# A change to a kernel

A Trainium2 kernel in Tile. Each change is traced through the code before it is run; then its result is given, and at the end why.

## The inputs

From the reference program:

~~~python
D_MODEL = 2048
BATCH = 1
SEQ = 512
DEPTH = 1
D_MIX = D_MODEL
GLA_HEADS = 4
GLA_DK = 64
GLA_DV = 128
GLA_GATE_RANK = 16
GLA_GATE_NORMALIZER = 16.0
HGRN_HEADS = 4
HGRN_DK = 128
HGRN_DV = 128
MLA_HEADS = 8
MLA_Q_RANK = 512
MLA_KV_RANK = 512
MLA_NOPE = 128
MLA_ROPE = 64
MLA_DV = 128
ROPE_THETA = 10000.0
D_FF = -(-8 * D_MODEL // (3 * 256)) * 256
CHUNK = 64
Q_BLOCK = 128
EPS = 1e-6
IN_SIZES = (
    GLA_HEADS * GLA_DK,
    GLA_HEADS * GLA_DK,
    GLA_HEADS * GLA_DV,
    GLA_GATE_RANK,
    GLA_HEADS * GLA_DV,
    HGRN_HEADS * HGRN_DK,
    HGRN_HEADS * HGRN_DK,
    HGRN_HEADS * HGRN_DV,
    HGRN_HEADS * HGRN_DV,
    MLA_Q_RANK,
    MLA_KV_RANK,
    MLA_ROPE,
)
D_IN = sum(IN_SIZES)
kernel_name = "hybrid_gla_hgrn2_mla_sandwich_trunk"
_first_inputs = setup_inputs
_narrow_inputs = setup_inputs
~~~

The reference program's inputs, by name, type and shape:

~~~text
x: float32 [1, 512, 2048]
positions: int32 [1, 512]
attn_pre_norm: float32 [1, 2048]
w_in: float32 [1, 2048, 4688]
gla_gate_w2: float32 [1, 16, 256]
gla_gate_b: float32 [1, 256]
gla_out_norm: float32 [1, 128]
hgrn_lb_logits: float32 [1, 512]
hgrn_out_norm: float32 [1, 128]
mla_q_norm: float32 [1, 512]
mla_wq_b: float32 [1, 512, 1536]
mla_kv_norm: float32 [1, 512]
mla_wkv_b: float32 [1, 512, 2048]
mla_out_norm: float32 [1, 1024]
w_out: float32 [1, 2048, 2048]
attn_post_norm: float32 [1, 2048]
ffn_pre_norm: float32 [1, 2048]
w_gate: float32 [1, 2048, 5632]
w_up: float32 [1, 2048, 5632]
w_down: float32 [1, 5632, 2048]
ffn_post_norm: float32 [1, 2048]
~~~

## The kernel

This version passes the check below. Parts that the changes do not touch are left out, as marked.

~~~python
from contextlib import ExitStack
import numpy as np
import concourse.bass as bass
import concourse.tile as tile
from concourse import mybir
F32 = mybir.dt.float32
F32R = mybir.dt.float32r
I32 = mybir.dt.int32
U8 = mybir.dt.uint8
AF = mybir.ActivationFunctionType
ALU = mybir.AluOpType
PSUM = bass.MemoryType.PSUM
P = 128
S = 512
D = 2048
KT = D // P
DFF = 5632
FT = DFF // P
EPS = 1e-6
NTT = S // P
# ... lines 21 to 26 stand in the diff
LEVELS = (64, 32, 16, 8, 4, 2, 1)
O_GQ, O_GK, O_GV, O_GLOW, O_GOUT = 0, 256, 512, 1024, 1040
O_HQ, O_HF, O_HI, O_HOUT = 1552, 2064, 2576, 3088
O_QC, O_KVC, O_KPE = 3600, 4112, 4624
C_PRE, C_POST, C_FFN = 0, 16, 32
C_MQ, C_MKV, C_MO = 48, 52, 56
C_GO, C_HO, C_LB, C_GB = 64, 65, 66, 70
C_INVF, C_SGN = 72, 73
NCC = 74
TWO_PI = 2.0 * np.pi
M23 = float(1.5 * 2 ** 23)
M34 = float(1.5 * 2 ** 34)
def _bits12(v):
    m, e = np.frexp(v)
    return float(np.ldexp(np.floor(m * 4096.0), e - 12))
CW1 = _bits12(TWO_PI)
CW2 = _bits12(TWO_PI - CW1)
CW3 = float(np.float32(TWO_PI - CW1 - CW2))
class Net:
# ... lines 46 to 51 left out
    def nm(self, s):
        self.uid += 1
        return f"{s}{self.uid}"
    def u(self, dt=F32):
        return self.U.tile([P, 512], dt, tag="u", name=self.nm("u"))
    def mx(self, dt=F32):
        return self.M.tile([P, 512], dt, tag="m", name=self.nm("m"))
    def sm(self, n=4, dt=F32):
        return self.C.tile([P, 8], dt, tag="small", name=self.nm("sm"), bufs=24)[:, :n]
    def acc(self):
        return self.PA.tile([P, 512], F32, tag="acc", name=self.nm("acc"))
    def aux(self):
        return self.PX.tile([P, 512], F32, tag="aux", name=self.nm("aux"))
    def hp(self, off=40000):
        return self.tc.high_priority(off)
    def wsplit(self, src, n=1024, pool=0):
        nc = self.nc
        with self.hp():
            st = self.R.tile([P, 1024], F32, tag="ws", name=self.nm("ws"), bufs=NWS)[:, :n]
            nc.sync.dma_start(st, src)
            h = self.R.tile([P, 1024], F32R, tag="wh", name=self.nm("wh"), bufs=NWH)[:, :n]
            nc.scalar.activation(h, st, AF.Copy)
            lo = self.R.tile([P, 1024], F32R, tag="wl", name=self.nm("wl"), bufs=NWL)[:, :n]
            d = n - pool
            nc.vector.tensor_tensor(lo[:, :d], st[:, :d], h[:, :d], op=ALU.subtract)
            if pool:
                nc.gpsimd.tensor_tensor(lo[:, d:], st[:, d:], h[:, d:], op=ALU.subtract)
        return h, lo
    def mm3(self, ps, ah, al, bh, bl, start, stop):
        mm = self.nc.tensor.matmul
        mm(ps, lhsT=ah, rhs=bh, start=start, stop=False)
        mm(ps, lhsT=ah, rhs=bl, start=False, stop=False)
        mm(ps, lhsT=al, rhs=bh, start=False, stop=stop)
    def split(self, src, hi=None, lo=None, alloc=None):
        alloc = alloc or self.u
        hi = alloc(F32R) if hi is None else hi
        lo = alloc(F32R) if lo is None else lo
        self.nc.scalar.activation(hi, src, AF.Copy)
        self.nc.vector.tensor_tensor(lo, src, hi, op=ALU.subtract)
        return hi, lo
    def gemm_fm(self, w, blk, xs, evac, ps=None):
        nk = len(xs)
        ps = ps or [self.acc(), self.acc()]
        for kc in range(nk // 4):
            wh, wl = self.wsplit(w[blk, kc])
            for k4 in range(4):
                k = kc * 4 + k4
                xh, xl = xs[k]
                for c in range(2):
                    sl = slice(k4 * 256 + c * P, k4 * 256 + (c + 1) * P)
# ... lines 102 to 105 left out
    def gemm_tm(self, w, blk, xs, evac):
        nk = len(xs)
        ps = [self.acc() for _ in range(NTT)]
        for kc in range(nk // 2):
            wh, wl = self.wsplit(w[blk, kc])
            for k2 in range(2):
                k = kc * 2 + k2
                xh, xl = xs[k]
                ws = slice(k2 * 512, (k2 + 1) * 512)
                for tt in range(NTT):
                    ts = slice(tt * P, (tt + 1) * P)
# ... lines 117 to 121 left out
    def rstd(self, ss, n, cols, eng=None):
        nc = self.nc
        eng = eng or nc.vector
        v = self.sm(cols)
        nc.vector.tensor_scalar(v, ss, 1.0 / n, EPS, op0=ALU.mult, op1=ALU.add)
        ii = self.sm(cols, I32)
        nc.vector.tensor_scalar(ii, v.bitcast(I32), 1, None, op0=ALU.logical_shift_right)
        y = self.sm(cols)
        nc.vector.tensor_scalar(y.bitcast(I32), ii, -1.0, 1597463007.0,
                                op0=ALU.mult, op1=ALU.add)
        w = self.sm(cols)
        eng.tensor_scalar(v, v, -0.5, None, op0=ALU.mult)
        for _ in range(3):
            eng.tensor_tensor(w, y, y, op=ALU.mult)
            eng.tensor_tensor(w, w, v, op=ALU.mult)
            if eng is nc.vector:
                eng.scalar_tensor_tensor(y, w, 1.5, y, op0=ALU.add, op1=ALU.mult)
            else:
                eng.tensor_scalar(w, w, 1.5, None, op0=ALU.add)
                eng.tensor_tensor(y, y, w, op=ALU.mult)
        return y
    def colsum(self, sqs, ps=None):
        ps = self.aux()[:, :NTT] if ps is None else ps
        for tt in range(NTT):
            for i, sq in enumerate(sqs):
                self.nc.tensor.matmul(ps[:, tt:tt + 1], lhsT=sq[:, tt * P:(tt + 1) * P],
                                      rhs=self.one, start=i == 0, stop=i == len(sqs) - 1)
        return ps
    def bcast(self, r):
        ps = self.aux()
        for tt in range(NTT):
            self.nc.tensor.matmul(ps[:, tt * P:(tt + 1) * P],
                                  lhsT=r[:, tt:tt + 1].broadcast_to([P, P]),
                                  rhs=self.ident, start=True, stop=True)
        return ps
    def colrms(self, sqs, n):
        return self.rstd(self.colsum(sqs), n, NTT)
    def run(self, ctx):
        tc, nc, t = self.tc, self.nc, self.t
        E = ctx.enter_context
        self.C = E(tc.tile_pool(name="cst", bufs=1))
        self.R = E(tc.tile_pool(name="ring", bufs=1))
        self.U = E(tc.tile_pool(name="uni", bufs=NU))
        self.PA = E(tc.tile_pool(name="pacc", bufs=4, space=PSUM))
        self.PX = E(tc.tile_pool(name="paux", bufs=4, space=PSUM))
        nc.scalar.preload_act_table_set("natural_log_exp_and_others")
        self.consts()
        with tc.tile_pool(name="mix", bufs=NMIX) as self.M:
            c = lambda shape, dt, name: self.M.tile(shape, dt, name=name, bufs=1)
            self.rmask = c([P, 512], F32, "rmask")
            self.causal = c([P, 640], F32, "causal")
            self.w2 = c([P, 256], F32, "w2")
            self.rbx = c([P, 512], F32, "rbx")
# ... lines 175 to 182 stand in the diff
        self.col = c([P, NCC], F32, "col")
        nc.scalar.dma_start(self.col, t["cols"])
        self.ident = c([P, P], F32, "ident")
        nc.scalar.dma_start(self.ident, t["ident"])
        self.one = c([P, 1], F32, "one")
        nc.gpsimd.memset(self.one, 1.0)
        self.lmask = c([P, 7 * 64], U8, "lmask")
    def g(self, i):
        return self.col[:, i:i + 1]
    def load_xk(self, k):
        nc, t = self.nc, self.t
        with self.hp():
            st = self.mx()
            nc.sync.dma_start(st, t["xT"][k])
            xh, xl = self.u(F32R), self.u(F32R)
            nc.scalar.activation(xh, st, AF.Copy, scale=self.g(C_PRE + k))
            nc.vector.scalar_tensor_tensor(xl, st, self.g(C_PRE + k), xh,
                                           op0=ALU.mult, op1=ALU.subtract)
            self.x.append((xh, xl))
        if k == 0:
            self.xss = st
            nc.scalar.activation(st, st, AF.Square)
        else:
            nc.scalar.activation(st, st, AF.Square)
            (nc.vector if k % 2 else nc.gpsimd).tensor_tensor(self.xss, self.xss, st, op=ALU.add)
    def first_blocks(self, w, evac):
        nc, t = self.nc, self.t
        self.x = []
        wz = self.mx(F32R)
        nc.vector.memset(wz.bitcast(F32), 0.0)
        wp = self.aux()
        for i in range(NWARM):
            nc.tensor.matmul(wp, lhsT=wz[:, :P], rhs=wz, start=True, stop=True)
        ps = [[self.acc(), self.acc()] for _ in range(2)]
        for kc in range(KT // 4):
            for b in range(2):
                if kc == 0 and b == 0:
                    self.load_xk(0)
                wh, wl = self.wsplit(w[b, kc])
# ... lines 222 to 227 left out
                for k4 in range(4):
                    k = kc * 4 + k4
                    xh, xl = self.x[k]
                    for c in range(2):
                        sl = slice(k4 * 256 + c * P, k4 * 256 + (c + 1) * P)
# ... lines 233 to 246 left out
    def mixer(self):
        nc, t = self.nc, self.t
        wf, wt = t["wf"], t["wt"]
        def scaled(dst, fn=None, mul=None):
            def ev(c, ps):
                o = self.u()
                dst.append(o)
                if mul is None:
                    nc.vector.tensor_tensor(o, ps, self.rbx, op=ALU.mult)
                else:
                    nc.vector.scalar_tensor_tensor(o, ps, mul, self.rbx,
                                                   op0=ALU.mult, op1=ALU.mult)
                if fn is not None:
                    nc.scalar.activation(o, o, fn)
            return ev
        def tokmaj(dst, fn=AF.Copy):
            def ev(tt, ps):
                o = self.u()
                dst.append(o)
                nc.scalar.activation(o, ps, fn, scale=self.rx[:, tt:tt + 1])
            return ev
        hf, hq, hi, gk, gq, gv, qc, kvc = ([] for _ in range(8))
# ... lines 269 to 296 left out
        self.gemm_tm(wt, 1, self.x, tokmaj(gv))
        self.qz = [self.u() for _ in range(4)]
# ... lines 299 to 302 left out
        del self.qz
# ... lines 304 to 312 left out
        for b in (3, 2):
            gates[b] = []
            self.gemm_tm(wt, b, self.x, tokmaj(gates[b], AF.Silu))
        del self.x
        kvn = [self.split(x) for x in kvc]
        qn = [self.split(x) for x in qc]
        def finish():
            for idx, o, r in done:
                sg = gates[2 + idx // 4]
                hs = slice(idx % 4 * P, (idx % 4 + 1) * P)
                for c in range(NTT):
                    cs = slice(c * P, (c + 1) * P)
                    nc.vector.scalar_tensor_tensor(o[:, cs], o[:, cs], r[:, c:c + 1],
                                                   sg[c][:, hs], op0=ALU.mult, op1=ALU.mult)
# ... lines 327 to 333 stand in the diff
        c = lambda n: self.C.tile([P, 4], F32, name=n)
        e, lb, self.lba, self.lbc, self.lbn = c("lbe"), c("lbv"), c("lba"), c("lbc"), c("lbn")
        nc.vector.tensor_tensor(e, lg, lg, op=ALU.subtract)
        nc.scalar.activation(e, e, AF.Exp)
        nc.vector.reciprocal(lb, e)
        nc.vector.tensor_tensor(e, e, lb, op=ALU.mult)
        nc.vector.tensor_tensor(lb, e, e, op=ALU.subtract)
# ... lines 341 to 343 left out
        nc.vector.tensor_tensor(self.lba, self.lba, e, op=ALU.add)
        nc.scalar.activation(self.lbc, lb, AF.Ln, scale=-1.0, bias=1.0)
        nc.vector.tensor_scalar(self.lbn, self.lba, -1.0, None, op0=ALU.mult)
    def softlog(self, src, bias=0.0):
        nc = self.nc
        l = self.mx()
        nc.scalar.activation(l, src, AF.Abs, bias=bias)
        nc.scalar.activation(l, l, AF.Exp, scale=-1.0)
        nc.scalar.activation(l, l, AF.Ln, bias=1.0)
        return l
    def scan(self, lg):
        b = self.mx()
        self.nc.vector.tensor_tensor_scan(b, self.rmask, lg, 0.0, op0=ALU.mult, op1=ALU.add)
        return b
    def hgrn_prep(self, h, x):
        nc = self.nc
        l = self.softlog(x)
        nc.vector.scalar_tensor_tensor(x, x, 0.0, l, op0=ALU.min, op1=ALU.subtract)
        nc.vector.tensor_scalar(x, x, self.lbc[:, h:h + 1], None, op0=ALU.add)
        l2 = self.softlog(x, self.lbn[:, h:h + 1])
        nc.vector.scalar_tensor_tensor(l, x, self.lba[:, h:h + 1], l2, op0=ALU.max, op1=ALU.add)
# ... lines 365 to 368 left out
    def low80(self):
        nc, t = self.nc, self.t
        ps = self.acc()
        for kc in range(2):
            wh, wl = self.wsplit(t["w80"][kc], 640)
            for k8 in range(8):
                k = kc * 8 + k8
                sl = slice(k8 * 80, (k8 + 1) * 80)
# ... lines 377 to 383 left out
        ps = self.aux()
        nc.tensor.matmul(ps, lhsT=self.w2[64:80, p * P:(p + 1) * P], rhs=low[64:80, :],
                         start=True, stop=True)
        z = self.mx()
        nc.scalar.activation(z, ps, AF.Identity, bias=self.g(C_GB + p))
# ... lines 389 to 391 left out
    def gla_group(self, q, k, b, esc, heads, done):
# ... lines 393 to 395 left out
        A = []
        for (_, _, p0, p1, _) in heads:
# ... lines 398 to 409 left out
        for li, s in enumerate(LEVELS):
# ... lines 411 to 430 left out
            if pair:
                qt = self.qz[self.nqz % len(self.qz)]
                self.nqz += 1
                for h in range(2):
                    hs = slice(64 * h, 64 * h + 64)
# ... lines 436 to 445 left out
            else:
                qt = self.M.tile([P, 256], F32, tag="qt", name=self.nm("qt"), bufs=4)
# ... lines 448 to 463 left out
        nc.scalar.activation(e, b, AF.Exp, scale=esc)
# ... lines 465 to 472 left out
        eb = self.sm(4)
        nc.vector.tensor_copy(eb, e.rearrange("p (c i) -> p c i", c=NTT)[:, :, P - 1])
        nc.gpsimd.tensor_tensor(e[:, P:], e[:, P:], q[:, P:], op=ALU.mult)
        ps = self.aux()
# ... lines 477 to 480 left out
        ps = self.aux()
# ... lines 482 to 485 left out
        st = self.mx()
# ... lines 487 to 493 left out
        ss = self.sm(NTT * nh)
        for hi, (v, vh, p0, p1, idx) in enumerate(heads):
# ... lines 496 to 511 left out
        rs = self.rstd(ss, P, NTT * nh)
# ... lines 513 to 532 left out
        nc.scalar.activation(self.sinT, r, AF.Sin, scale=self.g(C_SGN))
        nc.scalar.activation(r, r, AF.Sin, scale=0.5)
# ... lines 535 to 553 left out
        sqs = []
# ... lines 555 to 560 left out
        nc.vector.tensor_tensor(sqs[0], sqs[0], sqs[2], op=ALU.add)
        ps = self.bcast(self.colrms(sqs[:1], 512))
        for i, x in enumerate(xs):
            nc.vector.scalar_tensor_tensor(x, x, self.g(c0 + i), ps, op0=ALU.mult, op1=ALU.mult)
    def mla(self, qn, kvn, y):
        nc, t = self.nc, self.t
        mm = nc.tensor.matmul
        scale = (128 + 64) ** -0.5
        ssum = self.u()
        hd = {}
        vs, ropes = {}, {}
        def prep(h):
            if h % 4 == 0:
                vs[h // 4] = v = []
                def ev_v(tt, ps):
                    o = self.u()
                    nc.scalar.copy(o, ps)
                    v.append(o)
                self.gemm_tm(t["wkvv"], h // 4, kvn, ev_v)
            if h % 2 == 0:
                ps = self.acc()
                wh, wl = self.wsplit(t["wqr"][h // 2], 512)
                for k in range(4):
                    sl = slice(k * P, (k + 1) * P)
                    self.mm3(ps, wh[:, sl], wl[:, sl], *qn[k], k == 0, k == 3)
                with self.hp():
                    x = self.mx()
                    nc.scalar.copy(x, ps)
                    yy = self.mx()
                    self.rope(x, P, yy)
                    ropes[h], ropes[h + 1] = ra, rb = self.u(F32R), self.u(F32R)
                    nc.scalar.activation(ra[:64], yy[:64], AF.Copy)
                    nc.scalar.activation(rb[64:], yy[64:], AF.Copy)
                    nc.vector.tensor_tensor(yy[:64], yy[:64], ra[:64], op=ALU.subtract)
                    nc.vector.tensor_tensor(yy[64:], yy[64:], rb[64:], op=ALU.subtract)
                    nc.scalar.activation(ra[64:], yy[:64], AF.Copy)
                    nc.scalar.activation(rb[:64], yy[64:], AF.Copy)
            ps = [self.acc(), self.acc()]
            wh, wl = self.wsplit(t["wqk"][h, 0])
            for k in range(4):
                for c in range(2):
                    sl = slice(k * 256 + c * P, k * 256 + (c + 1) * P)
                    self.mm3(ps[c], wh[:, sl], wl[:, sl], *(qn, kvn)[c][k], k == 0, k == 3)
            with self.hp():
                hd[h] = self.split(ps[0]) + self.split(ps[1])
        def scores(h, tt):
            qh, ql, kh, kl = hd[h]
            rr = ropes[h]
            rs = slice(64 * (h % 2), 64 * (h % 2) + 64)
            ts = slice(tt * P, (tt + 1) * P)
# ... lines 611 to 626 left out
            nc.scalar.activation(s[:, :nk], s[:, :nk], AF.Exp, bias=nb, scale=scale,
                                 accum_out=l)
# ... lines 629 to 640 left out
        def pv(h, tt, pT):
            nonlocal po
            ts = slice(tt * P, (tt + 1) * P)
# ... lines 644 to 652 left out
            hi, lo = self.u(F32R), self.u(F32R)
# ... lines 654 to 658 left out
            else:
                sq = self.mx()
# ... lines 661 to 665 left out
        su, pu = {}, {}
        NUN = 8 * NTT
        for i in range(NUN + 3):
            if i < NUN:
                su[i] = scores(i // NTT, i % NTT)
            if i % NTT == 1 and i // NTT + 2 < 8:
                prep(i // NTT + 2)
# ... lines 673 to 675 left out
            if 0 <= j < NUN:
                pu[j] = transp(su.pop(j), (j % NTT + 1) * P)
            j = i - 3
            if j >= 0:
                pv(j // NTT, j % NTT, pu.pop(j))
        self.ssum = ssum
    def wout_chunk(self, y, b, kc, ps, ts=slice(0, S)):
        wh, wl = self.wsplit(self.t["wo"][b, kc])
        for k4 in range(4):
            k = kc * 4 + k4
            yh, yl = y[k]
            for c in range(2):
                sl = slice(k4 * 256 + c * P, k4 * 256 + (c + 1) * P)
                self.mm3(ps[c][:, ts], wh[:, sl], wl[:, sl], yh[:, ts], yl[:, ts],
                         k % 8 == 0, k % 8 == 7)
    def wout_pre(self, y):
        nc = self.nc
        for i in range(8):
            ps = self.aux()
            for c in range(NTT):
                cs = slice(c * P, (c + 1) * P)
                nc.tensor.transpose(ps[:, cs], y[i][:, cs], self.ident)
            gain = self.g(C_GO if i < 4 else C_HO)
            hi, lo = self.u(F32R), self.u(F32R)
            nc.scalar.activation(hi, ps, AF.Copy, scale=gain)
            nc.vector.scalar_tensor_tensor(lo, ps, gain, hi, op0=ALU.mult, op1=ALU.subtract)
            y[i] = (hi, lo)
        self.wps = {}
        for b in range(2):
# ... lines 705 to 782 stand in the diff
                    al = self.aux if kc else self.acc
                    ps[b, hf, kc // 2] = al()[:, :256], al()[:, :256]
                p = ps[b, hf, kc // 2]
                for k4 in range(4):
                    k = kc * 4 + k4
                    yh, yl = y[k]
                    for c in range(2):
                        sl = slice(k4 * 256 + c * P, k4 * 256 + (c + 1) * P)
                        self.mm3(p[c], wh[:, sl], wl[:, sl], yh[:, H[hf]], yl[:, H[hf]],
                                 k % 8 == 0, k % 8 == 7)
            return f
        def evac(b, hf):
            if hf == 0:
# ... lines 796 to 930 stand in the diff
                gr.append(self.u())
                nc.scalar.dma_start(gr[i], t["grow"][:, i * 512:(i + 1) * 512].broadcast_to([P, 512]))
# ... lines 933 to 939 stand in the diff
                ssc[tt] = self.C.tile([P, 4], F32, name=f"ssc{tt}")
            for c in range(2):
                cc = p * 2 + c
                f = self.u()
                nc.scalar.activation(f, ps[c], AF.Square, accum_out=ssc[tt][:, cc:cc + 1])
                nc.vector.tensor_tensor(f, ps[c], gr[cc], op=ALU.mult)
                fg[tt, cc] = f
        for p in range(2):
            ps = {tt: (self.acc(), self.aux()) for tt in range(NTT)}
            nlast = NLAST if p else 0
            for k in range(FT - nlast):
                wh, wl = self.wsplit(t["wd"][p, k])
                with self.hp():
                    hh, hl = self.split(hs[k], alloc=self.mx)
                if p == 0 and k == 8:
                    loads()
                for tt in range(NTT):
                    ts = slice(tt * P, (tt + 1) * P)
                    for c in range(2):
                        cs = slice(c * 512, (c + 1) * 512)
                        self.mm3(ps[tt][c], hh[:, ts], hl[:, ts], wh[:, cs], wl[:, cs],
                                 k == 0, k == FT - 1)
            if not p:
                for tt in range(NTT):
                    evac(p, tt, ps[tt])
                continue
            last = []
            for k in range(FT - nlast, FT):
                with self.hp():
                    st = self.R.tile([P, 1024], F32, tag="ws", name=self.nm("ws"), bufs=NWS)
                    nc.sync.dma_start(st, t["wd"][p, k])
                    last.append((self.split(hs[k], alloc=self.mx), [self.split(st[:, :512]),
                                                     self.split(st[:, 512:])]))
            for tt in range(NTT):
                ts = slice(tt * P, (tt + 1) * P)
# ... lines 975 to 978 left out
                ss = self.sm(1)
# ... lines 980 to 986 left out
def _fm(w, cols=None):
    if cols is not None:
        w = w[:, cols]
    k, n = w.shape
    return np.ascontiguousarray(
        w.reshape(k // 512, 4, P, n // 256, 256).transpose(3, 0, 2, 1, 4)
    ).reshape(n // 256, k // 512, P, 1024)
def _tm(w, cols):
    w = w[:, cols]
    k, n = w.shape
    return np.ascontiguousarray(
        w.reshape(k // 256, 2, P, n // 512, 512).transpose(3, 0, 2, 1, 4)
    ).reshape(n // 512, k // 256, P, 1024)
def _r(a, n):
    return np.arange(a, a + n)
def _layout(i):
    f = {k: np.asarray(v) for k, v in i.items()}
    a = {}
    a["xT"] = np.ascontiguousarray(
        f["x"][0].T).reshape(KT, P, S)
    w = f["w_in"][0]
    a["wf"] = _fm(w, np.concatenate([
        _r(O_HF, 512), _r(O_HQ, 512), _r(O_GK, 256), _r(O_GQ, 256),
        _r(O_QC, 512), _r(O_KVC, 512)]))
    a["wt"] = _tm(w, np.concatenate([_r(O_HI, 512), _r(O_GV, 512), _r(O_GOUT, 512),
                                     _r(O_HOUT, 512)]))
    a["w80"] = np.ascontiguousarray(
        w[:, np.concatenate([_r(O_KPE, 64), _r(O_GLOW, 16)])]
        .reshape(2, 8, P, 80).transpose(0, 2, 1, 3)).reshape(2, P, 640)
    q = f["mla_wq_b"][0]
    kv = f["mla_wkv_b"][0]
    a["wqr"] = np.ascontiguousarray(
        q[:, np.concatenate([_r(192 * h + 128, 64) for h in range(8)])]
        .reshape(4, P, 4, P).transpose(2, 1, 0, 3)).reshape(4, P, 512)
    a["wqk"] = _fm(np.concatenate(
        [m[:, c] for h in range(8) for m, c in ((q, _r(192 * h, 128)), (kv, _r(256 * h, 128)))],
# ... lines 1023 to 1030 stand in the diff
    a["pos"] = np.ascontiguousarray(f["positions"].reshape(1, S))
    a["grow"] = np.ascontiguousarray(f["ffn_post_norm"].reshape(1, D))
    T = lambda n: f[n][0].reshape(-1, P).T
    invf = np.float32(10000.0) ** (-np.arange(0, 64, 2, dtype=np.float32) / np.float32(64.0))
    sgn = np.where(np.arange(P) % 64 < 32, -1.0, 1.0).astype(np.float32)
    a["cols"] = np.ascontiguousarray(np.concatenate([
        T("attn_pre_norm"), T("attn_post_norm"), T("ffn_pre_norm"), T("mla_q_norm"),
        T("mla_kv_norm"), T("mla_out_norm"), T("gla_out_norm"), T("hgrn_out_norm"),
        T("hgrn_lb_logits"), T("gla_gate_b"), np.tile(invf, 4)[:, None], sgn[:, None]], axis=1))
    a["ident"] = np.eye(P, dtype=np.float32)
    j = np.arange(P)[:, None]
    ii = np.arange(64)[None, :]
    a["lmask"] = np.concatenate(
        [((j // (2 * s) == ii // s) & (j % (2 * s) < s)).astype(np.int32) for s in LEVELS], axis=1)
    a["rmask"] = np.ascontiguousarray(np.broadcast_to(
        (np.arange(S) % P != 0).astype(np.float32), (P, S)))
    a["causal"] = np.where(np.arange(640)[None, :] - 384 <= j, 0.0, -1e30).astype(np.float32)
    return a
def kernel(**inputs):
    import concourse.bacc as bacc
    from concourse.bass_utils import run_bass_kernel_spmd
    arrays = _layout(inputs)
# ... lines 1053 to 1059 stand in the diff
    r = run_bass_kernel_spmd(nc, [{n + "_in": v for n, v in arrays.items()}], core_ids=[0])
    return r.results[0]["out_y"].reshape(1, S, D)
~~~

## The check

Each version is built for the chip and then run in the instruction-level simulator with its race detector on. The run must end, and the outputs must be finite and agree with the reference within bounds. A version can fail by a data race, a semaphore race, a deadlock, NaN or inf, wrong values, a read of memory that it has not written, or a refusal by the build. The simulator fills memory that was never written with NaN and refuses most reads of bytes that still belong to an earlier tile. Tile gives a tile its slot at its first write; tiles of one tag take their slots in the order in which the code first writes them, while other ready work may be reordered; a deadlock over slots is found when the kernel is built. The race detector takes semaphore waits and drains, with what follows from them, as order. Queue order serves between TensorE's matmuls and transposes, except in the row-tile case below; on another engine it does not order a compute instruction's write after an earlier compute instruction's read, whatever the distance. It also counts as data races, when nothing orders them, two engines on one PSUM bank and 32-partition quadrant, reads included; two matmuls from different row tiles of one tiling mode into one bank and quadrant; and two Pool instructions in which different Q7 cores both read or both write the same 16 partitions, the cores being counted from each operand's start partition. A wait on an engine's compute instruction covers its earlier compute instructions. Most reads of SBUF or PSUM bytes last written under another tensor's name are refused, padding included.

## Change 1, to the kernel above

~~~diff
--- before.py
+++ after.py
@@ -21,6 +21,9 @@
 NU = 62
 NMIX = 17
 NEXT = 24
+NEA = 11
+NPRE = 20
+NUNIT = FT
 NLAST = 6
 NWARM = 0
 NWS, NWH, NWL = 3, 2, 2
@@ -175,8 +178,10 @@
             self.kph = c([P, 512], F32R, "kph")
             self.kpl = c([P, 512], F32R, "kpl")
             self.mixer()
+        with tc.tile_pool(name="ec", bufs=1, reuse_waits="tile") as self.EC:
+            self.wout()
         with tc.tile_pool(name="ext", bufs=NEXT, reuse_waits="tile") as self.M:
-            self.ffn()
+            self.down()
     def consts(self):
         nc, t = self.nc, self.t
         c = lambda shape, dt, name: self.C.tile(shape, dt, name=name)
@@ -327,7 +332,7 @@
                 y[idx] = o
         self.finish = finish
         self.mla(qn, kvn, y)
-        self.wout(y)
+        self.y = y
     def prep_lb(self):
         nc = self.nc
         lg = self.col[:, C_LB:C_LB + 4]
@@ -705,78 +710,59 @@
             self.wps[b] = [self.acc(), self.acc()]
             for kc in range(2):
                 self.wout_chunk(y, b, kc, self.wps[b])
-    def wout(self, y):
-        tc, nc, t = self.tc, self.nc, self.t
-        self.ms, self.xr = [], []
-        mss = self.mx()
-        def evac(b, p1, p2, ts=slice(0, S), first=True):
-            for c in range(2):
-                k = 2 * b + c
-                if first:
-                    self.ms.append(self.u())
-                m = self.ms[k][:, ts]
-                nc.vector.tensor_tensor(m, p2[c][:, ts], self.rbm[:, ts], op=ALU.mult)
-                nc.vector.tensor_tensor(m, m, p1[c][:, ts], op=ALU.add)
-                if k == 0:
-                    nc.scalar.activation(mss, m, AF.Square)
-                else:
-                    sq = self.mx()[:, ts]
-                    nc.scalar.activation(sq, m, AF.Square)
-                    (nc.vector if k > 11 else nc.gpsimd).tensor_tensor(
-                        mss[:, ts], mss[:, ts], sq, op=ALU.add)
-        def loadx(k):
-            x = self.u() if k < 8 else self.mx()
-            nc.sync.dma_start(x, t["xT"][k])
-            self.xr.append(x)
+    def wout(self):
+        tc, nc = self.tc, self.nc
+        y = self.y
+        self.ms = []
         p2 = {b: [self.aux(), self.aux()] for b in range(2)}
         for kc in range(2, 4):
             for b in range(2):
                 self.wout_chunk(y, b, kc, p2[b])
-        with self.hp():
-            for b in range(2):
-                for c in range(2):
-                    m, q = self.u(), self.mx()
-                    nc.scalar.copy(m, self.wps[b][c])
-                    nc.vector.tensor_copy(q, p2[b][c])
-                    self.ms.append(m)
-                    p2[b][c] = q
-        self.rbm = self.u()
-        nc.scalar.copy(self.rbm, self.bcast(self.colrms([self.ssum], 1024)))
-        for b in range(2):
-            for c in range(2):
-                k = 2 * b + c
-                m, q = self.ms[k], p2[b][c]
-                nc.gpsimd.tensor_tensor(q, q, self.rbm, op=ALU.mult)
-                nc.gpsimd.tensor_tensor(m, m, q, op=ALU.add)
-                sq = mss if k == 0 else q
-                nc.scalar.activation(sq, m, AF.Square)
-                if k:
-                    nc.gpsimd.tensor_tensor(mss, mss, sq, op=ALU.add)
-        for b in range(2, 6):
-            p1, p2 = [self.acc(), self.acc()], [self.aux(), self.aux()]
-            for kc in range(4):
-                self.wout_chunk(y, b, kc, (p1, p2)[kc // 2])
-            for k in range(4 * (b - 2), 4 * (b - 1)):
-                loadx(k)
+        with ExitStack() as ea:
+            self.M = ea.enter_context(tc.tile_pool(name="ea", bufs=NEA, reuse_waits="tile"))
             with self.hp():
-                evac(b, p1, p2)
-        with tc.manual_schedule(engines={mybir.EngineType.PE, mybir.EngineType.DVE,
-                                         mybir.EngineType.Activation, mybir.EngineType.Pool}):
-            self.bridge(y, mss)
-        with self.hp():
-            ss = self.sm(4)
-            nc.vector.reduce_sum(ss, self.ss2.rearrange("p (t k) -> p t k", t=NTT),
-                                 axis=mybir.AxisListType.X)
-            nc.scalar.copy(self.r2, self.bcast(self.rstd(ss, D, NTT)))
-        self.ffn_evac(0)
-    def bridge(self, y, mss):
-        nc, t = self.nc, self.t
+                for b in range(2):
+                    for c in range(2):
+                        m, q = self.u(), self.mx()
+                        nc.scalar.copy(m, self.wps[b][c])
+                        nc.vector.tensor_copy(q, p2[b][c])
+                        self.ms.append(m)
+                        p2[b][c] = q
+            with tc.manual_schedule(engines={mybir.EngineType.PE, mybir.EngineType.DVE,
+                                             mybir.EngineType.Activation, mybir.EngineType.Pool}):
+                self.bridge(p2, ea)
+    def ev(self):
+        return self.EC.tile([P, 256], F32, tag="ev", name=self.nm("ev"), bufs=5)
+    def gv(self):
+        return self.EC.tile([P, 512], F32, tag="g", name=self.nm("g"), bufs=4)
+    def bridge(self, q01, ea):
+        tc, nc, t, y = self.tc, self.nc, self.t, self.y
         H = (slice(0, 256), slice(256, 512))
-        self.us, self.hs = [], []
-        self.r2 = self.C.tile([P, 512], F32, name="r2")
+        tt_ = nc.vector.tensor_tensor
+        x2d, hd, pcd = t["x2d"], t["hd"], t["pcd"]
         ss = self.C.tile([P, 16], F32, name="ss2")
-        ps, rs, rm, sqs = {}, {}, {}, {}
-        self.x2d = t["x2d"]
+        mss = self.mx()
+        ps, rs, sqs = {}, {}, {}
+        hq = lambda: self.M.tile([P, 256], F32, tag="hq", name=self.nm("hq"), bufs=14)
+        rm = [self.EC.tile([P, 256], F32, name=f"rm{i}") for i in range(2)]
+        r2 = [self.EC.tile([P, 256], F32, name=f"r2{i}") for i in range(2)]
+        def ocolsum():
+            rs["o"] = self.colsum([self.ssum])
+        def orstd():
+            rs["o"] = self.rstd(rs["o"], 1024, NTT, nc.gpsimd)
+        def obcast():
+            rs["o"] = self.bcast(rs["o"])
+        def ocopy():
+            self.rbm = self.u()
+            nc.scalar.copy(self.rbm, rs["o"])
+        def ofix(k):
+            m, q = self.ms[k], q01[k // 2][k % 2]
+            nc.gpsimd.tensor_tensor(q, q, self.rbm, op=ALU.mult)
+            nc.gpsimd.tensor_tensor(m, m, q, op=ALU.add)
+            sq = mss if k == 0 else q
+            nc.scalar.activation(sq, m, AF.Square)
+            if k:
+                nc.gpsimd.tensor_tensor(mss, mss, sq, op=ALU.add)
         def wout_mm(b, kc, hf):
             def f(wh, wl):
                 if kc % 2 == 0:
@@ -796,135 +782,264 @@
                 self.ms += [self.u(), self.u()]
             for c in range(2):
                 m = self.ms[2 * b + c][:, H[hf]]
-                nc.vector.tensor_tensor(m, ps[b, hf, 1][c], self.rbm[:, H[hf]], op=ALU.mult)
-                nc.vector.tensor_tensor(m, m, ps[b, hf, 0][c], op=ALU.add)
+                tt_(m, ps[b, hf, 1][c], self.rbm[:, H[hf]], op=ALU.mult)
+                tt_(m, m, ps[b, hf, 0][c], op=ALU.add)
             sqs[b, hf] = []
             for c in range(2):
-                sq = self.M.tile([P, 256], F32, tag="qt", name=self.nm("qt"), bufs=4)
+                sq = hq()
                 nc.scalar.activation(sq, self.ms[2 * b + c][:, H[hf]], AF.Square)
+                if b < 7:
+                    nc.gpsimd.tensor_tensor(mss[:, H[hf]], mss[:, H[hf]], sq, op=ALU.add)
                 sqs[b, hf].append(sq)
         def colsum(hf):
             p = self.aux()
             for i in range(2):
                 tt = 2 * hf + i
                 ws = [mss[:, tt * P:(tt + 1) * P]]
-                ws += [q[:, i * P:(i + 1) * P] for q in sqs[6, hf] + sqs[7, hf]]
+                ws += [q[:, i * P:(i + 1) * P] for q in sqs[7, hf]]
                 for j, wq in enumerate(ws):
                     nc.tensor.matmul(p[:, i:i + 1], lhsT=wq, rhs=self.one,
                                      start=j == 0, stop=j == len(ws) - 1)
-            return p[:, :2]
-        def bcast(r):
+            rs[hf] = p[:, :2]
+        def rstd(hf):
+            rs[hf] = self.rstd(rs[hf], D, 2, nc.gpsimd)
+        def bcast(hf):
             p = self.aux()
             for i in range(2):
-                nc.tensor.matmul(p[:, i * P:(i + 1) * P], lhsT=r[:, i:i + 1].broadcast_to([P, P]),
+                nc.tensor.matmul(p[:, i * P:(i + 1) * P],
+                                 lhsT=rs[hf][:, i:i + 1].broadcast_to([P, P]),
                                  rhs=self.ident, start=True, stop=True)
-            return p[:, :256]
+            rs[hf] = p[:, :256]
+        def rcopy(dst, hf):
+            nc.scalar.copy(dst[hf], rs[hf])
+        xr = {}
+        def xload(hf, k):
+            xr[k] = hq()
+            nc.sync.dma_start(xr[k], t["xT"][k][:, H[hf]])
         def xk(hf, k):
-            ts = H[hf]
-            m, x = self.ms[k][:, ts], self.xr[k][:, ts]
+            m, x = self.ms[k][:, H[hf]], xr.pop(k)
             nc.vector.scalar_tensor_tensor(m, m, self.g(C_POST + k), rm[hf],
                                            op0=ALU.mult, op1=ALU.mult)
-            nc.gpsimd.tensor_tensor(x, x, m, op=ALU.add)
-        def uk(hf, k):
-            ts = H[hf]
-            x = self.xr[k][:, ts]
-            if hf == 0:
-                self.us.append((self.u(F32R), self.u(F32R)))
-            uh, ul = self.us[k][0][:, ts], self.us[k][1][:, ts]
-            gf = self.g(C_FFN + k)
-            nc.scalar.activation(uh, x, AF.Copy, scale=gf)
-            nc.vector.scalar_tensor_tensor(ul, x, gf, uh, op0=ALU.mult, op1=ALU.subtract)
+            nc.gpsimd.tensor_tensor(m, x, m, op=ALU.add)
+        trp = {}
         def tr(kq, tt):
-            p = self.aux()
+            p = trp[kq, tt] = self.aux()
             for k4 in range(4):
                 nc.tensor.transpose(p[:, k4 * P:(k4 + 1) * P],
-                                    self.xr[kq * 4 + k4][:, tt * P:(tt + 1) * P], self.ident)
+                                    self.ms[kq * 4 + k4][:, tt * P:(tt + 1) * P], self.ident)
+        def trout(kq, tt):
+            p = trp.pop((kq, tt))
             o, q = self.mx(), self.mx()
-            nc.scalar.copy(o, p)
-            nc.sync.dma_start(self.x2d[tt, kq], o)
-            nc.scalar.activation(q, o, AF.Square, accum_out=ss[:, 4 * tt + kq:4 * tt + kq + 1])
-        pf = {}
-        def ffn_mm(w, kc, hf):
+            nc.vector.tensor_copy(o, p)
+            nc.sync.dma_start(x2d[tt, kq], o)
+            nc.scalar.activation(q, p, AF.Square, accum_out=ss[:, 4 * tt + kq:4 * tt + kq + 1])
+        def rstd2(hf):
+            r = self.sm(2)
+            nc.vector.reduce_sum(r, ss[:, 8 * hf:8 * hf + 8].rearrange("p (t k) -> p t k", t=2),
+                                 axis=mybir.AxisListType.X)
+            rs[hf] = self.rstd(r, D, 2, nc.gpsimd)
+        A = {n: [None] * 8 for n in ("A11", "A12", "A22", "S1", "S2", "S3", "S4")}
+        def asplit(n, k, x):
+            a = A[n][k] = self.u(F32R)
+            nc.scalar.activation(a[:, :256], x, AF.Copy)
+            tt_(a[:, 256:], x, a[:, :256], op=ALU.subtract)
+        def uk(hf, k):
+            m = self.ms[k][:, H[hf]]
+            nc.vector.scalar_tensor_tensor(m, m, self.g(C_FFN + k), r2[hf],
+                                           op0=ALU.mult, op1=ALU.mult)
+            if hf == 0:
+                asplit(("A11", "A12")[k // 8], k % 8, m)
+        def spair(k):
+            a11, a21 = (self.ms[k][:, h] for h in H)
+            a12, a22 = (self.ms[k + 8][:, h] for h in H)
+            s = [hq() for _ in range(4)]
+            tt_(s[2], a11, a21, op=ALU.subtract)
+            tt_(s[0], a21, a22, op=ALU.add)
+            asplit("S3", k, s[2])
+            tt_(s[1], s[0], a11, op=ALU.subtract)
+            asplit("S1", k, s[0])
+            tt_(s[3], a12, s[1], op=ALU.subtract)
+            asplit("S2", k, s[1])
+            asplit("S4", k, s[3])
+            asplit("A22", k, a22)
+        un = [{} for _ in range(NUNIT)]
+        cnt = [0, 0]
+        wgu = t["wgu"]
+        def raw(pool, tag, u, q):
+            st = pool.tile([P, 1024], F32, tag=tag, name=self.nm(tag), bufs=3)
+            nc.sync.dma_start(st, wgu[u, q])
+            return st
+        def sp(x, pool=0):
+            i = cnt[0] % 3
+            cnt[0] += 1
+            a, b, n = (self.R, "", 2) if i < 2 else (self.EB, "x", 1)
+            h = a.tile([P, 1024], F32R, tag="wh" + b, name=self.nm("wh"), bufs=n)
+            nc.scalar.activation(h, x, AF.Copy)
+            lo = a.tile([P, 1024], F32R, tag="wl" + b, name=self.nm("wl"), bufs=n)
+            d = 1024 - pool
+            tt_(lo[:, :d], x[:, :d], h[:, :d], op=ALU.subtract)
+            if pool:
+                nc.gpsimd.tensor_tensor(lo[:, d:], x[:, d:], h[:, d:], op=ALU.subtract)
+            return h, lo
+        def tmp():
+            return self.EB.tile([P, 1024], F32, tag="wt", name=self.nm("wt"), bufs=4)
+        def prep(u, n, pre):
+            d = un[u]
+            if n == 1:
+                if pre:
+                    return self.wsplit(wgu[u, 0], 1024, 256)
+                d["11"] = raw(self.R, "ws", u, 0)
+                return sp(d["11"])
+            if n == 2:
+                if pre:
+                    return self.wsplit(wgu[u, 1], 1024, 256)
+                d["21"] = raw(self.R, "ws", u, 1)
+                return sp(d["21"])
+            if n == 6:
+                if u < NPRE:
+                    d["11"] = raw(self.R, "ws", u, 0)
+                    d["21"] = raw(self.R, "ws", u, 1)
+                    d["p1"], d["g"] = self.ev(), self.gv()
+                    nc.sync.dma_start(d["p1"], pcd[u, 0])
+                    nc.sync.dma_start(d["g"][:, :256], pcd[u, 1])
+                d["12"] = raw(self.EB, "wsx", u, 2)
+                d["22"] = raw(self.EB, "wsx", u, 3)
+                d["t1"], d["t2"] = tmp(), tmp()
+                tt_(d["t1"], d["12"], d["11"], op=ALU.subtract)
+                tt_(d["t2"], d["22"], d["t1"], op=ALU.subtract)
+                return sp(d["t2"])
+            if n == 7:
+                x = tmp()
+                tt_(x, d["22"], d["12"], op=ALU.subtract)
+                return sp(x)
+            if n == 5:
+                return sp(d["t1"])
+            if n == 3:
+                return sp(d["22"])
+            x = tmp()
+            tt_(x, d["t2"], d["21"], op=ALU.subtract)
+            return sp(x)
+        KIND = {1: "A11", 2: "A12", 3: "S4", 4: "A22", 5: "S1", 6: "S2", 7: "S3"}
+        def prod(u, n, pre):
             def f(wh, wl):
-                if w not in pf:
-                    al = self.aux if w else self.acc
-                    pf[w] = al(), al()
-                for k4 in range(4):
-                    k = kc * 4 + k4
-                    uh, ul = self.us[k]
-                    for c in range(2):
-                        sl = slice(k4 * 256 + c * P, k4 * 256 + (c + 1) * P)
-                        self.mm3(pf[w][c][:, H[hf]], wh[:, sl], wl[:, sl],
-                                 uh[:, H[hf]], ul[:, H[hf]], k == 0, k == KT - 1)
+                cnt[1] += 1
+                p = (self.acc if pre or cnt[1] % 2 else self.aux)()[:, :256]
+                for k in range(8):
+                    a, c = A[KIND[n]][k], slice(k * P, (k + 1) * P)
+                    self.mm3(p, wh[:, c], wl[:, c], a[:, :256], a[:, 256:], k == 0, k == 7)
+                un[u][n] = p
             return f
-        items = [(t["wo"][b, kc], wout_mm(b, kc, hf))
-                 for hf in range(2) for b in (6, 7) for kc in range(4)]
-        items += [(t[("wg", "wu")[w]][0, kc], ffn_mm(w, kc, hf))
-                  for hf in range(2) for kc in range(4) for w in range(2)]
-        TR = {21: (0, 0), 22: (0, 1), 23: (1, 0), 24: (1, 1), 25: (2, 0), 26: (2, 1), 27: (3, 0),
-              28: (3, 1)}
-        TRB = {26: [(0, 2)], 27: [(0, 3)], 28: [(1, 2), (1, 3)], 29: [(2, 2)], 30: [(2, 3), (3, 2)],
-               31: [(3, 3)]}
-        def side(i):
-            for hf, o in ((0, 0), (1, 8)):
-                j = i - o
-                if j == 4:
-                    evac(6, hf)
-                elif j == 8:
-                    evac(7, hf)
-                elif j == 10:
-                    rs[hf] = self.rstd(colsum(hf), D, 2, nc.gpsimd)
-                elif j == 12:
-                    rm[hf] = bcast(rs[hf])
-                a = 2 * (j - 13)
-                if 0 <= a < 16:
-                    xk(hf, a)
-                    xk(hf, a + 1)
-                if 2 <= a < 18:
-                    uk(hf, a - 2)
-                    uk(hf, a - 1)
-            if i in TR:
-                tr(*TR[i])
-            for z in TRB.get(i, ()):
-                tr(*z)
-        w = self.wsplit(items[0][0])
-        for i, (_, fn) in enumerate(items):
-            nxt = self.wsplit(items[i + 1][0], 1024, 256) if i + 1 < len(items) else None
-            side(i)
-            fn(*w)
-            w = nxt
-        self.ss2 = ss
-        self.pgu = pf[0], pf[1]
-    def ffn_block(self, b):
-        pg, pu = [self.acc(), self.acc()], [self.aux(), self.aux()]
-        self.pgu = pg, pu
-        for w, ps in ((self.t["wg"], pg), (self.t["wu"], pu)):
-            for kc in range(4):
-                wh, wl = self.wsplit(w[b, kc])
-                for k4 in range(4):
-                    k = kc * 4 + k4
-                    for c in range(2):
-                        sl = slice(k4 * 256 + c * P, k4 * 256 + (c + 1) * P)
-                        self.mm3(ps[c], wh[:, sl], wl[:, sl], *self.us[k], k == 0, k == KT - 1)
-    def ffn_evac(self, b):
-        nc = self.nc
-        pg, pu = self.pgu
-        with self.hp():
-            for c in range(2):
-                h = self.u() if len(self.hs) < NU - 34 else self.mx()
-                g = self.mx()
-                nc.vector.tensor_tensor(g, pg[c], self.r2, op=ALU.mult)
-                nc.scalar.activation(g, g, AF.Silu)
-                nc.vector.tensor_tensor(h, pu[c], self.r2, op=ALU.mult)
-                nc.vector.tensor_tensor(h, h, g, op=ALU.mult)
-                self.hs.append(h)
-    def ffn(self):
+        def pevac(u, n, pre):
+            d = un[u]
+            p = d.pop(n)
+            if n == 1:
+                d["p1"] = self.ev()
+                nc.scalar.copy(d["p1"], p)
+                if pre:
+                    nc.sync.dma_start(pcd[u, 0], d["p1"])
+            elif n == 2:
+                if pre:
+                    c = self.ev()
+                    tt_(c, p, d["p1"], op=ALU.add)
+                    nc.sync.dma_start(pcd[u, 1], c)
+                else:
+                    d["g"] = self.gv()
+                    tt_(d["g"][:, :256], p, d["p1"], op=ALU.add)
+            elif n == 6:
+                d["u2"] = self.ev()
+                tt_(d["u2"], p, d["p1"], op=ALU.add)
+            elif n == 7:
+                d["u3"] = self.ev()
+                tt_(d["u3"], p, d["u2"], op=ALU.add)
+            elif n == 5:
+                d["v"], d["u4"] = self.gv(), self.ev()
+                tt_(d["u4"], p, d["u2"], op=ALU.add)
+                tt_(d["v"][:, 256:], p, d["u3"], op=ALU.add)
+            elif n == 3:
+                tt_(d["v"][:, :256], p, d["u4"], op=ALU.add)
+            else:
+                tt_(d["g"][:, 256:], d["u3"], p, op=ALU.subtract)
+                nc.scalar.activation(d["g"], d["g"], AF.Silu)
+        def hout(u):
+            d = un[u]
+            tt_(d["v"], d["v"], d["g"], op=ALU.mult)
+            nc.sync.dma_start(hd[u], d["v"])
+            un[u] = None
+        items = [(lambda b=b, kc=kc: self.wsplit(t["wo"][b, kc], 1024, 256), wout_mm(b, kc, hf))
+                 for hf in range(2) for b in range(2, 8) for kc in range(4)]
+        NB = 24
+        pre_, post = {}, {}
+        def at(d, i, f, *args):
+            d.setdefault(i, []).append((f, args))
+        at(post, 0, ocolsum)
+        at(pre_, 2, orstd)
+        at(post, 3, obcast)
+        at(pre_, 5, ocopy)
+        for k in range(4):
+            at(pre_, 5 + 2 * k, ofix, k)
+        for hf in range(2):
+            o = hf * NB
+            for b in range(2, 8):
+                at(pre_, o + 4 * (b - 2) + 5, evac, b, hf)
+            z = o + NB
+            at(post, z + 1, colsum, hf)
+            at(pre_, z + 3, rstd, hf)
+            at(post, z + 3, bcast, hf)
+            at(pre_, z + 5, rcopy, rm, hf)
+            for k in range(KT):
+                at(pre_, z + 3 + k // 2, xload, hf, k)
+                at(pre_, z + 5 + k // 2, xk, hf, k)
+            for kq in range(4):
+                for tt in range(2):
+                    at(post, z + 7 + 2 * kq, tr, kq, 2 * hf + tt)
+                    at(pre_, z + 8 + 2 * kq, trout, kq, 2 * hf + tt)
+            at(pre_, z + 15, rstd2, hf)
+            at(post, z + 15, bcast, hf)
+            at(pre_, z + 17, rcopy, r2, hf)
+            if hf == 0:
+                for k in range(KT):
+                    at(pre_, z + 17 + k * 3 // 8, uk, hf, k)
+            else:
+                for k in range(8):
+                    at(pre_, z + 17 + 2 * k, uk, hf, k)
+                    at(pre_, z + 17 + 2 * k, uk, hf, k + 8)
+                    at(pre_, z + 18 + 2 * k, spair, k)
+        for u in range(NPRE):
+            for n in (1, 2):
+                i = len(items)
+                items.append((lambda u=u, n=n: prep(u, n, True), prod(u, n, True)))
+                at(pre_, i + 1, pevac, u, n, True)
+        npre = len(items)
+        for u in range(NUNIT):
+            for n in ((6, 7, 5, 3, 4) if u < NPRE else (1, 2, 6, 7, 5, 3, 4)):
+                i = len(items)
+                items.append((lambda u=u, n=n: prep(u, n, False), prod(u, n, False)))
+                at(pre_, i + 1, pevac, u, n, False)
+            at(pre_, i + 2, hout, u)
+        ready = []
+        eb = None
+        for i in range(len(items) + 2):
+            for f, args in sorted(pre_.get(i, ()), key=lambda v: v[0] is not rcopy):
+                f(*args)
+            look = i + (1 if i + 1 < npre else 2)
+            while len(ready) <= min(look, len(items) - 1):
+                if len(ready) == npre:
+                    ea.close()
+                    eb = ea.enter_context(tc.tile_pool(name="eb", bufs=1, reuse_waits="tile"))
+                    self.EB = eb
+                ready.append(items[len(ready)][0]())
+            if i < len(items):
+                items[i][1](*ready[i])
+                ready[i] = None
+            for f, args in post.get(i, ()):
+                f(*args)
+    def down(self):
         nc, t = self.nc, self.t
-        for b in range(1, DFF // 256):
-            self.ffn_block(b)
-            self.ffn_evac(b)
-        hs = self.hs
-        del self.us
+        hs = []
+        for k in range(FT):
+            h = self.u() if k < NU - 34 else self.mx()
+            nc.sync.dma_start(h, t["hd"][k])
+            hs.append(h)
         gr, x2 = [], {}
         def loads():
             for i in range(4):
@@ -933,7 +1048,7 @@
             for tt in range(NTT):
                 for c in range(4):
                     x2[tt, c] = self.u()
-                    nc.scalar.dma_start(x2[tt, c], self.x2d[tt, c])
+                    nc.scalar.dma_start(x2[tt, c], t["x2d"][tt, c])
         fg, ssc = {}, {}
         def evac(p, tt, ps):
             if p == 0:
@@ -1023,8 +1138,9 @@
         axis=1))
     a["wkvv"] = _tm(kv, np.concatenate([_r(256 * h + 128, 128) for h in range(8)]))
     a["wo"] = _fm(f["w_out"][0])
-    a["wg"] = _fm(f["w_gate"][0])
-    a["wu"] = _fm(f["w_up"][0])
+    a["wgu"] = np.ascontiguousarray(np.stack([f["w_gate"][0], f["w_up"][0]])
+                                    .reshape(2, 2, 8, P, FT, P).transpose(4, 0, 1, 3, 2, 5)
+                                    ).reshape(FT, 4, P, 1024)
     a["wd"] = np.ascontiguousarray(
         f["w_down"][0].reshape(FT, P, 2, 1024).transpose(2, 0, 1, 3))
     a["w2"] = np.ascontiguousarray(f["gla_gate_w2"][0])
@@ -1053,7 +1169,8 @@
     nc = bacc.Bacc("TRN2", target_bir_lowering=False, num_devices=1)
     t = {n: nc.dram_tensor(n + "_in", v.shape, mybir.dt.from_np(v.dtype),
                            kind="ExternalInput").ap() for n, v in arrays.items()}
-    t["x2d"] = nc.dram_tensor("x2d", (4, 4, P, 512), F32, kind="Internal").ap()
+    for n, shape in (("x2d", (4, 4, P, 512)), ("hd", (FT, P, 512)), ("pcd", (NPRE, 2, P, 256))):
+        t[n] = nc.dram_tensor(n, shape, F32, kind="Internal").ap()
     out = nc.dram_tensor("out_y", (S, D), F32, kind="ExternalOutput").ap()
     with tile.TileContext(nc, schedule_with_timeline_sim=True) as tc, ExitStack() as ctx:
         Net(tc, t, out).run(ctx)
~~~

### Trace

1. The diff, hunk by hunk.
 - Constants: NEA=11, NPRE=20, NUNIT=44.
 - `run`: pool "ec" around `wout()`, then "ext" around `down()`. `mixer` stores `self.y`.
 - `wout`: new pool "ea"; blocks 2 to 5 move into the bridge.
 - `bridge`: item list with `pre_`/`post` tables. Tags hq(14), ev(5), g(4), ws, wsx(3), wt(4), wh/wl, whx/wlx(1). PSUM acc and aux.
 - FFN: seven products per 128-wide unit, in half-bank tiles. DRAM tensors hd and pcd.
 - `down`: loads hs from hd. `_layout`: wg/wu become wgu.

2. Algebra. `wgu` has index q = 2*(gate/up) + feature half, so q 0..3 are B11, B21, B12, B22, as `prep` names them. In `spair`, S3=a11-a21, S1=a21+a22, S2=S1-a11, S4=a12-S2. In `prep`, T1=B12-B11, T2=B22-T1, n=7 gives B22-B12, and the last branch gives T2-B21. `pevac` gives C11=P1+P2, U2=P1+P6, U3=U2+P7, U4=U2+P5, C22=P5+U3, C12=P3+U4, C21=U3-P4. These are Winograd's formulas. g holds C11|C21 (gate, both token halves) and v holds C12|C22 (up). `wh[:, c]` with c=k*128 is feature tile k, matching `A[...][k]`. hd[u] is 128 hidden features by 512 tokens, as wd[p,k] expects. Values agree.

3. Operands. Every PSUM subtract or add has one PSUM input. `rstd(..., nc.gpsimd)` reads PSUM in its first VectorE op only, and its Pool ops use SBUF tiles. `ofix` is Pool on SBUF copies. The Trainium skill bars GpSimd from PSUM, and no such operand appears. Products are 256 columns in one bank.

4. Order of the chain, half 0 (z=24). Is rbm ready at evac(2,0)? At pre 5 the insertion order is ocopy, ofix(0), evac, so rbm and the first write of mss precede the adds. evac(7,0) is at 25, colsum at post 25, rstd 27, bcast post 27, rcopy 29 (sorted first), xk 29 to 36. `tr` for kq=3 is at post 37, after xk(15) at 36. trout runs 32 to 38, rstd2 at 39, bcast post 39, rcopy r2 at 41, and uk 41 to 46 overwrites ms after the transposes. Half 1 is the same with z=48: uk 65 to 79, spair 66 to 80. Product 1 begins at item 48, after A11/A12 are complete at 46. Unit items start at 48+40=88, after 80. Closed.

5. U slots (62). At pre 44: ms 16, y 32, rbm 1, A 11, so 60. Pre 45 brings A to 14, so 63 on paper. But item 44 (b=7, hf=1, kc=0) was the last reader of y[0..3], 8 tiles, and stands earlier in PE order: 55. In spair k, 5 tiles are taken and ms[k], ms[k+8] end: peak 32+5(k+1)-2k, at k=7 58. It fits with no cycle.

6. PSUM. Aux: at post 31, block 3 of half 1 holds two (from item 30) and two transposes make four. trout at 32 and evac at 33 release them before post 33. At item 34 the trout of pre 34 has run, so all four are free. acc: block b+1 takes two while block b's two wait for evac one item later, four in all. Item 48 takes one beside block 7's two. Later products take acc up to item 87 and then alternate acc/aux, with evacuation at i+1. Do different engines meet on a bank in trout? VectorE and ScalarE both read p. Tile serializes same-bank pairs of engines within a tensor. Closed.

7. Small tags. mx in ea: four q, mss, then two per trout, 11 slots. hq: about four to six x tiles, two to four squares, or four in spair, 14 slots. ev: when the next p1 is prepared at a unit's fourth item, u3 and u4 live, so three of five. g: g and v of unit u plus g of u+1, then v after; hout of u runs at item two of u+1, so four suffice. wt: t1, t2, x7, x4, and t1 ends at prep 5. wsx: 12 ends at prep 7, 22 at prep 3. ws: 11 and 21, where 21 ends in prep 4 before the next unit's load.

8. Weight slots at the change of lookahead. At i=86, ready reaches 87. At i=87 `look` is 89, so items 88 and 89 are prepared before `items[87]`. cnt[0] gives 88 and 89 both R slots, of which there are two per tag, and 87 still holds one. Does this lock? ACT for 89 waits for PE 87. PE 87 needs its own earlier weights and an acc slot evacuated by earlier pevac, nothing behind ACT 89. It is a stall, not a cycle. Afterwards item i+2 of the EB class waits for i-1, and of the R class for i-1 or older, all already issued.

9. Pool swap. `ea.close()` comes at len(ready)==88, i=87; the last mx/hq users are spair(7) at 80 and the x2d DMAs of trout. EB tiles take those bytes and are written before reading (DMA, then DVE/ACT). Later pevac uses EC only. How the builder takes a pool change inside a manual schedule is not printed.

10. Space, in bytes. U 62*2048=126976. R 7*4096=28672. C as printed: col 320, ident 512, one 32, lmask 448, small 768, lb 160, ss2 64, ssc 128, in all 2432. EC 4096+5120+8192=17408. EA 11*2048+14*1024=36864; EB 3*4096+2*4096+4*4096=36864. Sum 212352. The Trainium skill gives about 208 KiB usable. Slack is about 500, barring unprinted tiles of C; rx would be 32. It fits on the printed lines.

11. First writers. pcd[u,0] and pcd[u,1] are written at pevac(u,1/2,True), items 49 to 88. The read of pcd[0] is prepared at i=87, and that of pcd[19] far later, when both exist. hd[u] is written in hout. The last is at pre len+1, which `range(len(items)+2)` reaches, and `down` reads it after. x2d is written as before. All these go through tracked DRAM APs.

12. `down`. hs takes 28 u and 16 mx of 24, leaving eight mx for splits. u: 28+4+16+8=56, and the 24 tiles of `last` come after hs in U were consumed. The A tiles end with unit 43, which waits on nothing in `down`. Closed.

13. Forecast. No fault was found. The riskiest access is the wh write of item 89 while 87 holds a slot. It closes because PE 87 needs only weights from earlier in the order. Residual risk is the margin of about 500 bytes and the pool swap inside the manual schedule. A pass is expected.

Verdict before the run: it passes the check (chance of passing: 77 in 100).

### Result

The version passed the check.

## Why change 1 passed

A near version read memory that it had not written, or went out of bounds:

~~~text
RuntimeError: Attempt to read data for sbuf tensor m1139_5634 (id: 929) accessed memory that's potentially conflicting with
  - m844_4564 (line 61, 
~~~

From that version to this one:

~~~diff
--- before.py
+++ after.py
@@ -977,5 +977,5 @@
         at(pre_, 5, ocopy)
         for k in range(4):
-            at(pre_, 6 + 2 * k, ofix, k)
+            at(pre_, 5 + 2 * k, ofix, k)
         for hf in range(2):
             o = hf * NB
~~~

The narrowest place is the first write of `mss`. Only `ofix(0)` writes it without reading it: `sq = mss if k == 0 else q`, then the full-width Square. Every `evac` with `b < 7` adds into it: `nc.gpsimd.tensor_tensor(mss[:, H[hf]], mss[:, H[hf]], sq, op=ALU.add)`. The first of these, `evac(2, 0)`, stands at `pre_` 5. With `at(pre_, 5 + 2 * k, ofix, k)`, `ofix(0)` is also at 5. It was registered before the `evac` loop, and the stable sort moves only `rcopy`. So the order is `ocopy`, `ofix(0)`, `evac(2, 0)`, and the add reads written bytes.

The near version placed `ofix(0)` at 6. Its add at 5 then read `mss` while the bytes were last written under another name. The message refuses a read of m1139_5634 that conflicts with m844_4564; m1139 is likely `mss`, whose name `mx` builds from "m", though the message does not name the source line. Besides, the later Square would have overwritten block 2's half-0 sums (not run). The deciding rule is the check's: most reads of SBUF or PSUM bytes last written under another tensor's name are refused, such an add's among them.

On a chip. No chip run of this version is shown, and a pass in the simulator leaves that open.

The trace in hindsight. The forecast was right. Step 4 decided it: "the insertion order is ocopy, ofix(0), evac" is exactly the order that the near version lacked. Recounted: 212352 bytes in step 10, slack about 500; 63 on paper against 55 in step 5; peak 58 at k=7; items 88 and 89 prepared before `items[87]`. Step 13 named the write of item 89 as the riskiest access, while the evidence points to the first write of `mss`. Step 9 left the pool change inside the manual schedule to builder behaviour, and step 10 rested on printed tiles only; the run settles both for the build and simulator.

To carry over. When work is moved into numbered slots of a hand-written schedule, find the one entry that initialises each accumulator and check that it precedes the first read-modify-write, including registration order within an equal slot.
